# A change to a kernel

A Trainium2 kernel in raw Bass. Each change is traced through the code before it is run; then its result is given, and at the end why.

## The inputs

From the reference program:

~~~python
D_MODEL = 1024
BATCH = 1
SEQ = 512
DEPTH = 1
CTX_LEN = 256
GRID_W = 64
HEAD_DIM = 128
N_Q_HEADS = D_MODEL // HEAD_DIM
N_KV_HEADS = N_Q_HEADS // 4
GQA_GROUP = N_Q_HEADS // N_KV_HEADS
ROPE_AXIS_DIM = HEAD_DIM // 2
ROPE_THETA = 10000.0
Q_BLOCK = 128
CONV_DIM = D_MODEL
CONV_WIDTH = 31
PEER_HEADS = 8
PEER_N_KEYS = 128
PEER_EXPERTS = PEER_N_KEYS * PEER_N_KEYS
PEER_TOPK = 16
PEER_KEY_DIM = 256
PEER_HALF = PEER_KEY_DIM // 2
PEER_CHUNK = 128
N_MOD = 6
EPS = 1e-6
Q_W = N_Q_HEADS * HEAD_DIM
KV_W = N_KV_HEADS * HEAD_DIM
IN_SPLITS = (Q_W, Q_W + KV_W, Q_W + 2 * KV_W, Q_W + 2 * KV_W + 2 * CONV_DIM, Q_W + 2 * KV_W + 2 * CONV_DIM + D_MODEL)
IN_W = IN_SPLITS[-1] + D_MODEL
HEAD_DIM_2 = 64
MOBA_HEADS = D_MODEL // 128
MOBA_WIDTH = MOBA_HEADS * HEAD_DIM_2
DIFF_HEADS = D_MODEL // 256
DIFF_QK_WIDTH = DIFF_HEADS * 2 * HEAD_DIM_2
DIFF_VDIM = 2 * HEAD_DIM_2
DIFF_WIDTH = DIFF_HEADS * DIFF_VDIM
MIX_WIDTH = MOBA_WIDTH + DIFF_WIDTH
MOBA_BLOCK = 256
def setup_inputs(seed=0):
    out = dict(first_inputs(seed))
    for name, value in second_inputs(seed + 1).items():
        if name != "x":
            out[name + "_2"] = value
    return out
def setup_inputs(seed=0):
    import zlib
    import numpy as np
    out = dict(_drawn_inputs(seed))
    spreads = {}
    factors = {'ctx': 4.842,
     'b_mod': 3.986,
     'norm1_g': 3.053,
     'q_norm_g': 8.0,
     'k_norm_g': 8.0,
     'conv_b': 8.0,
     'conv_ln_g': 2.921,
     'conv_ln_b': 8.0,
     'norm_g_2': 4.241,
     'moba_q_norm_2': 8.0,
     'moba_k_norm_2': 8.0,
     'diff_q_norm_2': 7.897,
     'diff_k_norm_2': 8.0,
     'lambda_q1_2': 4.359,
     'lambda_k1_2': 3.419,
     'lambda_q2_2': 3.068,
     'lambda_k2_2': 8.0,
     'diff_subln_2': 24.776}
    for name, (base, spread) in spreads.items():
        noise = np.random.default_rng([zlib.crc32(name.encode()), seed]).standard_normal(out[name].shape)
        drawn = base * np.exp(spread * noise) if base else spread * noise
        out[name] = __import__('jax').numpy.asarray(drawn.astype(out[name].dtype))
    for name, factor in factors.items():
        out[name] = (out[name] * factor).astype(out[name].dtype)
    return out
~~~

## The kernel

This version passes the check below. Parts that the changes do not touch are left out, as marked.

~~~python
from collections import namedtuple
from contextlib import ExitStack
import numpy as np
import concourse.bass as bass
from concourse import mybir
F32 = mybir.dt.float32
F32R = mybir.dt.float32r
U32 = mybir.dt.uint32
ALU = mybir.AluOpType
ACT = mybir.ActivationFunctionType
AX = mybir.AxisListType.X
T = 512
# ... lines 13 to 16 left out
NRAW = 4
NRING = 5
MROW = 512
NG = 32
NPARK = 16
NT = 384
NGB = 7
NOH = 11
# ... lines 25 to 42 left out
def attention_jobs():
    jobs = [None] * 32
    for cb, n in zip(range(2, 8), (5, 10, 14, 19, 23, 28)):
        jobs[n], jobs[n + 1] = ("w_u", 8 + cb), ("w_u", cb)
    for m, n in zip(range(5, 16), (0, 2, 3, 8, 12, 13, 17, 18, 22, 26, 27)):
        jobs[n] = ("w_g", m)
    return jobs
EARLY = [("w_u", 8), ("w_u", 0), ("w_u", 9), ("w_u", 1)] + [("w_g", m) for m in range(5)]
def stream_plan():
    def mv(w, g):
# ... lines 53 to 61 stand in the diff
        for w, g in (("u", NPARK + m), ("v", m), ("v", NPARK + m)):
            p += [(w, 4 * g + j) for j in range(4)]
    for g in (0, 1, 2, 4, 5, 6, 3, 7):
        p += mv("w_in2", g)
    return p + mv("w_out2", 0) + mv("w_out2", 1)
PLAN = stream_plan()
CH = {key: n for n, key in enumerate(PLAN)}
RING = {}
for _n, _key in enumerate(PLAN):
    if _key[0] != "w_mod":
        RING[_n] = len(RING)
BY_RING = list(RING)
V_ORDER = [g for m in range(NPARK) for g in (m, NPARK + m)]
GATHERED = [0]
for _m in range(NPARK):
    for _n in range(12):
        _k = 2 if 4 <= _n < 8 else 1
        if _m == NPARK // 2 and _n < 4:
            _k = (0, 1, 1, 2)[_n]
        GATHERED.append(GATHERED[-1] + _k)
# ... lines 82 to 92 left out
def second_order():
    out = []
    kinds = [("m", n) for n in range(16)] + [("d", n) for n in range(16)]
    for n in range(36):
        if n >= 4:
            out.append((kinds[n - 4][0] + "C", kinds[n - 4][1]))
        if 3 <= n < 35:
            out.append((kinds[n - 3][0] + "B", kinds[n - 3][1], 0))
        if n < 32:
            out.append((kinds[n][0] + "A", kinds[n][1]))
        out += FILL.get(n, [])
        if 3 <= n < 19:
            out.append(("mB", n - 3, 1))
        if n in (32, 33, 34):
            out.append(("dD", n - 32))
    return out + [("dD", 3), ("dD", 4)]
SECOND = second_order()
def psum_plan():
    uses, n_full, n_free = {}, [0] * 8, [0] * 8
    def use(tag, b, reads=1, fulls=1):
        need = n_free[b]
        n_full[b] += fulls
        n_free[b] += reads
        uses[tag] = Use(b, n_full[b], need, n_free[b])
# ... lines 117 to 125 left out
    for n, key in enumerate(EARLY):
# ... lines 127 to 135 left out
    for n, job in enumerate(attention_jobs()):
        use(("t", n, 0), 4)
        use(("t", n, 1), 5)
        if n + 2 < 32:
            for i in range(2):
                use(("s", n + 2, i), 2 * (n % 2) + i)
        if job:
            use(("j", n), 6)
        if n >= 1 and (n - 1) % 2 == 1:
            use(("y", n - 1), 7, 2)
    use(("y", 31), 7, 2)
    use(("mu",), 4)
# ... lines 148 to 156 stand in the diff
    for k in range(8):
        use(("h2", k), k % 4)
    for i in range(2):
        use(("xt", i), 6 + i)
        use(("g2", i), 4 + i)
    for m in range(16):
        use(("pq", m), m % 4)
    for j in range(4 * NPARK):
        use(("pk", j), 4 + j % 2)
# ... lines 166 to 173 left out
    for g in range(NPARK, NG):
# ... lines 175 to 195 left out
        elif what in ("mA", "dA"):
# ... lines 197 to 199 left out
        elif what in ("mB", "dB"):
            use(("tp", what[0], n, step[2]), 2)
        elif what in ("mC", "dC"):
# ... lines 203 to 214 left out
def ring_plan():
    out, n_chunk = {}, 0
    def inner(n):
        nonlocal n_chunk
        n_chunk += 1
        out[n] = ("chunk", n_chunk)
    def last(key, tag):
        out[CH[key]] = (f"full{USES[tag].bank}", USES[tag].full)
    for n, key in enumerate(PLAN):
        w, i = key[0], key[1]
        if w == "w_mod":
# ... lines 226 to 233 left out
        elif w == "u":
            last(key, ("pk", i) if i < 4 * NPARK else ("du", i // 4, i % 4))
# ... lines 236 to 240 left out
        elif w in ("w_ao", "w_co", "w_o"):
            last(key, (w[2:] if w != "w_o" else "wo", i))
        elif w == "w_pq":
            last(key, ("pq", i))
        elif key in EARLY:
            last(key, ("e", EARLY.index(key)))
    for n, job in enumerate(attention_jobs()):
        if job:
            last(job, ("j", n))
    return out
USED = ring_plan()
# ... lines 252 to 258 stand in the diff
    _w = "lov" if _c in LOW_DVE else "lo"
    _n[_w] += 1
    LOW[_c] = (_w, _n[_w])
ROOTS = {name: n + 1 for n, name in enumerate(
    ["x", "ctx", "qn0", "qn1", "qn2", "kn", "qn3", "conv", "h20", "h21", "h22", "h23", "r1", "r2",
     "n0", "n1", "n2", "n3", "sub2", "sub3"])}
LOW_V = [1, 3, 5, 6, 7]
LOW_G = [0, 2, 4]
SIGNALS = (
    "vecs", "ident", "iota", "rows", "cos", "sin", "ctx", "x", "crow", "crow1", "modw0", "modw1", "modw2", "modw3", "modw4", "modw5", "modw6", "modw7",
    "raw0", "raw1", "raw2", "raw3", "pkg0", "pkg1", "pkg2", "sga", "sgc", "x1", "keys", "pk0", "pk1", "pk2",
    "wd0", "wd1", "early_g0", "early_w0", "early_w1",
    "ga0", "ga1", "ga2", "ga3", "ga4", "ga5", "ga6", "wg0", "wg1", "gt0", "fin_g", "mrow", "out",
    "hi", "lo", "lov", "chunk", "wmod",
    "var", "std",
    "dve", "ones", "cs", "xs", "neg", "pinv", "m1b", "m1c", "kn", "qn", "conv", "sub", "cn", "mg", "mRl", "cRv",
    "hcv", "hxv", "h2v", "h3v", "h2s", "top", "weigh", "oh", "prod", "prodl", "h3s", "yb", "xn",
    "neg2", "diag", "eid", "sp", "x2", "pmix", "mixd", "gated", "expin", "lamin",
# ... lines 277 to 283 stand in the diff
    with ctx:
        s = {n: ctx.enter_context(nc.semaphore("s_" + n)) for n in SIGNALS}
        for i in range(8):
            s[f"full{i}"] = ctx.enter_context(nc.semaphore(f"s_full{i}"))
        full = [s[f"full{i}"] for i in range(8)]
        free = [ctx.enter_context(nc.semaphore(f"s_free{i}")) for i in range(8)]
        bank = [ctx.enter_context(nc.psum_tensor(f"bank{i}", [128, 512], F32)) for i in range(8)]
        def at(name, kb, shape, dt=F32):
# ... lines 292 to 300 left out
        raw = at("raw", 8, [128, NRAW, 1024])
        Rh = at("Rh", 24, [128, NRING, 1024], F32R)
        Rl = at("Rl", 44, [128, NRING, 1024], F32R)
        XAh, XAl = at("XAh", 72, [128, 8, 512], F32R), at("XAl", 88, [128, 8, 512], F32R)
        XBh, XBl = at("XBh", 104, [128, 8, 512], F32R), at("XBl", 120, [128, 8, 512], F32R)
        XA, XB = (XAh, XAl), (XBh, XBl)
# ... lines 307 to 310 left out
        modw = [at(f"modw{i}", o, [128, 1024]) for i, o in enumerate(
# ... lines 312 to 329 left out
        pkg = [at(f"pkg{i}", FB + o, [128, 512]) for i, o in enumerate((58, 60, 34))]
        P1 = [at(f"P1_{i}", FB + o, [128, 768]) for i, o in enumerate((28, 31, 64))]
# ... lines 332 to 334 left out
        lt = [at(f"lt{i}", FB + 2 + 2 * i, [128, 512]) for i in range(4)]
# ... lines 336 to 361 left out
        pk = [at(f"pk{i}", FB + o, [128, NT]) for i, o in enumerate((34, 42, 68))]
# ... lines 363 to 367 left out
        ohA = at("ohA", FB + 60, [128, NOH, 128])
        ohB = at("ohB", FB + 65.5, [128, NOH, 128])
        ga = [at(f"ga{i}", o, [128, 1024])
              for i, o in enumerate((FB + 60, FB + 64, FB + 32, FB + 36, FB + 40, 128, 132))]
# ... lines 372 to 378 left out
        sq2 = [at(f"sq2_{i}", o, [128, 256]) for i, o in enumerate((FB + 70.5, 135))]
# ... lines 380 to 382 left out
        Pb = [at(f"Pb{i}", o, [128, 512]) for i, o in enumerate((FB + 62, FB + 64, FB + 66, FB + 68, 64, 66, 68, 70))]
# ... lines 384 to 411 left out
        JOB = {n: CH[job] for n, job in enumerate(jobs) if job}
        GATES = [("e", 4 + m) for m in range(5)] + [("j", n) for n, job in enumerate(jobs) if job and job[0] == "w_g"]
        GATE_OF = {n: int(job[1]) for n, job in enumerate(jobs) if job and job[0] == "w_g"}
# ... lines 415 to 417 left out
        for cb in range(8):
            for part, key in enumerate((("w_u", 8 + cb), ("w_u", cb))):
                GLU[cb, part] = ("e", EARLY.index(key)) if cb < 2 else ("j", jobs.index(key))
        def sync_program(e):
            made = 0
            def loads(upto):
                nonlocal made
                while made <= min(upto, len(PLAN) - 1):
                    n = made
                    if n >= NRAW:
                        if n - NRAW in MODS:
                            e.wait_ge(s["wmod"], MODS[n - NRAW])
                        else:
                            low, count = LOW[n - NRAW]
                            e.wait_ge(s[low], count)
                    e.dma_start(raw[:, n % NRAW, :], key_ap(PLAN[n])).then_inc(s[f"raw{n % NRAW}"], 16)
                    made += 1
# ... lines 435 to 444 left out
            for k in range(8):
                for i in range(2):
                    if k == 7 and i == 1:
                        e.wait_ge(s["ssq"], 4)
                    e.dma_start(modw[2 * k + i][:, :], a["w_mod"][8 * i + k]).then_inc(s[f"modw{k}"], 16)
                if k == 0:
                    e.dma_start(vecs[:, :], a["vecs"]).then_inc(s["vecs"], 16)
                if k in (1, 4):
                    loads(k // 4 * 2 + 1)
                if k == 3:
                    e.dma_start(cs[:, :, :], a["ctx"].rearrange("(b p) d -> p b d", p=128)).then_inc(s["ctx"], 16)
            e.wait_ge(s["ssq"], 6)
            e.dma_start(crow[:, 1, :], a["crow"][1].partition_broadcast(128)).then_inc(s["crow1"], 16)
            for n, key in enumerate(EARLY):
                loads(CH[key] + 4)
                if key[0] == "w_g":
                    store_gate(key[1])
            for n in range(32):
                if n in JOB:
# ... lines 464 to 470 stand in the diff
            e.dma_start(sga[:, :, :], gg[0:8].rearrange("m p t -> p m t")).then_inc(s["sga"], 16)
            loads(CH["w_ao", 7] + 1)
            e.dma_start(sgc[:, :, :], gg[8:16].rearrange("m p t -> p m t")).then_inc(s["sgc"], 16)
            loads(CH["w_o", 2])
# ... lines 475 to 482 stand in the diff
                loads(CH["u", j] + 4)
                store_parked(j)
            def load_weights(p, lo, hi, name):
                g = V_ORDER[p]
                e.dma_start(wg[p % 2][:, lo:hi, :], wd[lo:hi, :, 4 * g:4 * g + 4, :].rearrange("q i j t -> i q (j t)")
                            ).then_inc(s[name], 16)
            def load_parked(p, name):
                g = V_ORDER[p]
                e.dma_start(gt[0][:, :, :], gd[4 * g:4 * g + 4].rearrange("j p t -> p j t")).then_inc(s[name], 16)
            for q in range(12):
                loads(CH["u", 52 + q] + 4)
# ... lines 494 to 509 left out
            for m in range(NPARK):
                for j in range(4):
                    loads(CH["u", 4 * (NPARK + m) + j] + 4)
                for p in (2 * m + 2, 2 * m + 3):
                    if p < NG:
                        e.wait_ge(s["prod"], 4 * (p - 1))
                        load_weights(p, 0, 12, f"wg{p % 2}")
                        if p % 2 == 0:
                            if m == 0:
                                for sm, count in pk_stores(4 * NPARK):
# ... lines 520 to 522 left out
                    for j in range(4):
                        loads(CH["v", 4 * V_ORDER[p - 2] + j] + 4)
            loads(CH["v", 4 * NG - 1] + 4)
# ... lines 526 to 528 left out
            e.wait_ge(s["h3g"], 3)
            e.dma_start(mrow[:, :], a["mrow"]).then_inc(s["mrow"], 16)
            loads(len(PLAN) - 1)
# ... lines 532 to 538 left out
            for sm, count in pk_stores(4 * NPARK):
# ... lines 540 to 544 left out
        def tensor_program(e):
            def hold(tag):
                u = USES[tag]
                if u.need:
                    e.wait_ge(free[u.bank], u.need)
                return bank[u.bank], full[u.bank]
            def chunk(key):
                n = CH[key]
                low, count = LOW[n]
                e.wait_ge(s[low], count)
                r = RING[n] % NRING
                return Rh[:, r, :], Rl[:, r, :]
            def mm3(o, sh, sl, mh, ml, first, last):
                e.matmul(o, sh, mh, start=first, stop=False)
                e.matmul(o, sh, ml, start=False, stop=False)
                return e.matmul(o, sl, mh, start=False, stop=last)
# ... lines 561 to 565 left out
            def gemm_T(key, X, tag, ready=None, t0=0):
                hi, lo = chunk(key)
                o, done = hold(tag)
                for k in range(8):
                    if ready:
                        ready(k)
                    c = slice(k * 128, k * 128 + 128)
                    t = mm3(o[:, 0:T - t0], hi[:, c], lo[:, c], X[0][:, k, t0:T], X[1][:, k, t0:T], k == 0, k == 7)
                t.then_inc(done, 1)
            def gemm_tok_chunk(key, q, work, X_of, ready=None):
                hi, lo = chunk(key)
                for n, tag in enumerate(work):
                    X, tb = X_of[n]
                    if q == 0:
                        o, done = hold(tag)
                    else:
                        o, done = bank[USES[tag].bank], full[USES[tag].bank]
                    for kk in range(2):
# ... lines 584 to 586 left out
                        c = slice(kk * 512, kk * 512 + 512)
                        tok = slice(tb * 128, tb * 128 + 128)
                        t = mm3(o[:, :], X[0][:, k, tok], X[1][:, k, tok], hi[:, c], lo[:, c], k == 0, k == 7)
                    if q == 3:
                        t.then_inc(done, 1)
                    elif n == len(work) - 1:
                        t.then_inc(s["chunk"], 1)
            def turned(name, src, nb, ready):
                for k in range(8):
                    o, done = hold((name, k))
# ... lines 597 to 607 left out
            for g in range(2):
                for q in range(4):
                    gemm_tok_chunk(("w_qkv", g, q), q, [("q", g, tb) for tb in range(4)], [(XA, tb) for tb in range(4)],
                                   (lambda n, k: blocks("hx", k) if n == 0 else None) if g == 0 else None)
            turned("hc", cs, 2, cs_ready)
            for q in range(4):
                gemm_tok_chunk(("w_qkv", 2, q), q, [("v", n) for n in range(6)],
                               [(XA, tb) for tb in range(4)] + [(XB, tb) for tb in range(2)],
                               lambda n, k: blocks("hc", k) if n == 4 else None)
            for n, key in enumerate(EARLY):
                gemm_T(key, XA, ("e", n))
            for h in range(2):
                for i, n0, nn in ((0, 0, 4), (1, 4, 2)):
                    o, done = hold(("kT", h, i))
# ... lines 622 to 627 left out
            for h in range(8):
                o, done = hold(("qT", h))
# ... lines 630 to 634 left out
            def scores1(n):
# ... lines 636 to 639 left out
                for i, c0, w in ((0, 0, 512), (1, 512, 256)):
                    o, done = hold(("s", n, i))
                    e.matmul(o[:, 0:w], qT[:, h, qb * 128:(qb + 1) * 128], kT[:, h // 4, c0:c0 + w],
                             start=True, stop=True).then_inc(done, 1)
            def turn1(n):
                for i, k0, nk in ((0, 0, 4), (1, 4, 2)):
                    o, done = hold(("t", n, i))
# ... lines 647 to 652 left out
            def values1(n):
                h, half = n // 4, (n % 4) // 2
                o, done = hold(("y", n))
# ... lines 656 to 663 left out
            for n, job in enumerate(jobs):
# ... lines 665 to 667 left out
                if job:
                    gemm_T(job, XA, ("j", n))
# ... lines 670 to 672 left out
            def merge_att(cb):
                if cb == 0:
                    e.wait_ge(free[7], USES["y", 31].done)
                gemm_T(("w_ao", cb), XB, ("ao", cb))
            for cb in range(6):
                merge_att(cb)
            o, done = hold(("mu",))
            e.wait_ge(s["ones"], 1)
            for cb in range(8):
                e.wait_ge(s["conv"], cb + 1)
                t = e.matmul(o[:, :], ones[:, :], cout[:, cb, :], start=(cb == 0), stop=(cb == 7))
            t.then_inc(done, 1)
            merge_att(6)
            o, _ = hold(("var",))
            for cb in range(8):
                e.wait_ge(s["sqc"], cb + 1)
# ... lines 689 to 700 stand in the diff
                gemm_T(("w_o", cb), XB, ("wo", cb), merged_ready if cb == 0 else None)
            def add_T(name, y_, ready):
                for tb in range(4):
                    for i in range(2):
                        o, done = hold((name, tb, i))
                        if tb == 0 and i == 0:
                            ready()
                        for k in range(4):
                            t = e.transpose(o[:, k * 128:(k + 1) * 128], y_(4 * i + k, slice(tb * 128, (tb + 1) * 128)),
                                            ident[:, :])
                        t.then_inc(done, 1)
            def y1_ready():
                e.wait_ge(free[3], USES["wo", 7].done)
# ... lines 714 to 716 left out
            def turned_back(k):
                u = USES["h2", k]
                y = USES["xt", k // 4]
                if k % 4 == 0:
                    hold(("xt", k // 4))
# ... lines 722 to 727 left out
            for k in range(8):
                o, done = hold(("h2", k))
# ... lines 730 to 738 left out
            for m in range(16):
                gemm_T(("w_pq", m), XA, ("pq", m), (lambda k: blocks("h2", k)) if m == 0 else None)
                if m == 10:
                    e.wait_ge(s["diag"], 1)
                    for i in range(2):
                        o, done = hold(("g2", i))
# ... lines 745 to 748 left out
            def parked(j):
                hi, lo = chunk(("u", j))
                o, done = hold(("pk", j))
                for k in range(8):
                    c = slice(k * 128, k * 128 + 128)
                    t = mm3(o[:, 0:NT], hi[:, c], lo[:, c], XAh[:, k, 128:T], XAl[:, k, 128:T], k == 0, k == 7)
# ... lines 755 to 762 left out
            def scores2(tb):
# ... lines 764 to 766 left out
                for q in range(4):
                    o, done = hold(("sc", tb, q))
# ... lines 769 to 773 left out
            def by_pair(tb):
                o, done = hold(("bp", tb))
# ... lines 776 to 788 left out
            for q in range(12):
                steps = parked(52 + q)
                for t4 in range(8):
                    o, done = hold(("oh", q, t4))
                    for r in range(4):
                        tok = 32 * q + 4 * t4 + r
                        slot = tok % NOH
                        if r % 2:
                            e.wait_ge(s["ohA"], tok // 2 + 1)
                        e.wait_ge(s["oh"], tok + 1)
                        t = e.matmul(o[:, r * 128:(r + 1) * 128], ohA[:, slot, :], ohB[:, slot, :], start=True, stop=True)
                    t.then_inc(done, 1)
                    next(steps)
            def second(p, j):
                hi, lo = chunk(("v", 4 * V_ORDER[p] + j))
# ... lines 804 to 806 left out
                for tb in range(3):
                    o = [bank[2 * tb], bank[2 * tb + 1]]
                    if first:
                        for i in range(2):
                            hold(("y2", tb, i))
                    tok = slice(tb * 128, tb * 128 + 128)
                    for i in range(2):
                        e.matmul(o[i][:, :], XGh[:, x, tok], hi[:, 512 * i:512 * i + 512], start=first, stop=False)
                    for i in range(2):
                        e.matmul(o[i][:, :], XGh[:, x, tok], lo[:, 512 * i:512 * i + 512], start=False, stop=False)
                    for i in range(2):
                        t = e.matmul(o[i][:, :], XGl[:, x, tok], hi[:, 512 * i:512 * i + 512], start=False, stop=last)
                        if last:
                            t.then_inc(full[2 * tb + i], 1)
                if not last:
                    t.then_inc(s["chunk"], 1)
            for m in range(NPARK):
                for j in range(4):
                    gemm_T(("u", 4 * (NPARK + m) + j), XA, ("du", NPARK + m, j), t0=128)
# ... lines 826 to 831 left out
            def project(g, q):
                gemm_tok_chunk(("w_in2", g, q), q, [("pj", g, tb) for tb in range(4)], [(XA, tb) for tb in range(4)],
                               (lambda n, k: blocks("h3", k) if n == 0 else None) if g == 0 else None)
            def turn2(kind, blk):
                o, done = hold(("tu", kind, blk))
# ... lines 837 to 853 left out
            def turned_mixed(k):
                o, done = hold(("tm", k))
# ... lines 856 to 863 left out
            def out_chunk(g, q):
                gemm_tok_chunk(("w_out2", g, q), q, [("out", g, tb) for tb in range(4)],
                               [(XA, tb) for tb in range(4)], mixed_ready if g == 0 else None)
            n_ss = 0
            for step in SECOND:
# ... lines 869 to 875 left out
                elif what in ("mA", "dA"):
# ... lines 877 to 879 left out
                    for half in range(2):
                        o, done = hold(("ss", n_ss))
# ... lines 882 to 890 left out
                elif what in ("mB", "dB"):
# ... lines 892 to 894 left out
                    o, done = hold(("tp", what[0], n, half))
# ... lines 896 to 902 left out
                elif what == "mC":
                    j, qb = n // 4, n % 4
                    o, done = hold(("ap", "m", n))
# ... lines 906 to 915 left out
                elif what == "dC":
                    h, qb = n // 4, n % 4
                    o, done = hold(("ap", "d", n))
# ... lines 919 to 936 left out
        def scalar_program(e):
            split = 0
            def ahead(last):
                nonlocal split
                while split <= min(last, len(PLAN) - 1):
                    n = split
                    split += 1
                    if n in MODS:
                        continue
                    r = RING[n]
                    e.wait_ge(s[f"raw{n % NRAW}"], 16 * (n // NRAW + 1))
                    if r >= NRING:
                        read, count = USED[BY_RING[r - NRING]]
                        e.wait_ge(s[read], count)
                    e.activation(Rh[:, r % NRING, :], raw[:, n % NRAW, :], ACT.Copy).then_inc(s["hi"], 1)
# ... lines 952 to 954 left out
            def high(name, X, off, n, tmp, chunks=None):
                for k in range(8):
                    if chunks and k - 1 in chunks:
                        ahead(chunks[k - 1])
# ... lines 959 to 980 left out
            high("hx", XA, 0, 512, tmps1, {0: 1, 5: 3})
            e.wait_ge(s["crow1"], 16)
            e.activation(crow[:, 1, :], crow[:, 1, :], ACT.Silu).then_inc(s["sc"], 1)
            def queries(g):
                ahead(CH["w_qkv", g, 3] + 3)
# ... lines 986 to 1002 left out
            ahead(CH["w_qkv", 2, 0])
# ... lines 1004 to 1006 left out
            for q in range(4):
                ahead(CH["w_qkv", 2, q] + 3)
                if q in (1, 3):
                    queries_norm((q + 1) // 2)
            for n in range(6):
                u = USES["v", n]
                e.wait_ge(full[u.bank], u.full)
                if n == 5:
                    e.wait_ge(s["hcg"], 3)
# ... lines 1016 to 1034 left out
            for n, key in enumerate(EARLY):
                ahead(CH[key] + 3)
# ... lines 1037 to 1092 left out
            for n, job in enumerate(jobs):
# ... lines 1094 to 1098 left out
                if job:
                    ahead(JOB[n] + 3)
# ... lines 1101 to 1105 left out
                    values1(n - 1)
            values1(31)
            ahead(CH["w_ao", 2])
            e.wait_ge(s["sga"], 16)
            for m in range(8):
                e.activation(sga[:, m, :], sga[:, m, :], ACT.Sigmoid).then_inc(s["sgas"], 1)
            ahead(CH["w_ao", 7])
            for cb in range(8):
                e.wait_ge(s["sub"], cb + 1)
# ... lines 1115 to 1141 stand in the diff
            for b in range(4):
                u = USES["x1", b, 1]
                e.wait_ge(free[u.bank], u.done)
                if b:
                    e.wait_ge(s["sqd"], b)
                e.activation(jk2[:, :], x1[:, b, :], ACT.Square, accum_out=sml[:, 128 + 2 * b:129 + 2 * b]
                             ).then_inc(s["sqd"], 1)
                root(f"h2{b}", sml[:, 129 + 2 * b:130 + 2 * b])
            high("h2", XA, 0, 512, lu)
# ... lines 1151 to 1156 left out
            for m in range(16):
                ahead(CH["w_pq", m] + 4)
# ... lines 1159 to 1169 left out
            def park(j0, n):
                for j in range(j0, j0 + n):
                    ahead(CH["u", j] + 3)
# ... lines 1173 to 1199 left out
            for q in range(12):
                w = wb[q % 2]
                for t4 in range(8):
# ... lines 1203 to 1208 left out
                    if t4 == 0:
                        ahead(CH["u", 52 + q] + 3)
# ... lines 1211 to 1224 left out
            for m in range(NPARK):
                for j in range(4):
                    g = NPARK + m
                    ahead(CH["u", 4 * g + j] + 3)
                    if m == NPARK // 2 and j == 0:
# ... lines 1230 to 1238 left out
                for j in range(4):
                    ahead(CH["v", 4 * m + j] + 3)
# ... lines 1241 to 1245 left out
                for j in range(4):
                    ahead(CH["v", 4 * (NPARK + m) + j] + 3)
                    if m < NPARK - 1:
                        weighed(2 * m + 2, j)
            for b in range(4):
                e.wait_ge(s["x2"], b + 1)
                for i, v in enumerate((x1, yb)):
# ... lines 1253 to 1260 left out
            high("h3", XA, 0, 512, lu)
            def project(g, q):
                ahead(CH["w_in2", g, q] + 3)
# ... lines 1264 to 1291 left out
            def mixed_high(k):
# ... lines 1293 to 1297 left out
                e.activation(XAh[:, k, :], bank[u.bank][:, :], ACT.Copy).then_inc(s["tmh"], 1)
            n_ss = 0
            for step in SECOND:
# ... lines 1301 to 1360 left out
                elif what == "out":
                    ahead(CH["w_out2", 0, n] + 3)
            for k in range(4, 8):
                mixed_high(k)
            ahead(len(PLAN) - 1)
        def gpsimd_program(e):
            made = 0
            def lows(last):
                nonlocal made
                while made <= min(last, len(PLAN) - 1):
                    n = made
                    made += 1
                    if n in MODS or n in LOW_DVE:
                        continue
                    r = RING[n]
                    e.wait_ge(s["hi"], r + 1)
                    e.tensor_tensor(Rl[:, r % NRING, :], raw[:, n % NRAW, :], Rh[:, r % NRING, :].bitcast(F32),
                                    ALU.subtract).then_inc(s["lo"], 1)
            def low(name, X, off, n, tmp, chunks=None):
                for k in LOW_G:
                    if chunks and k - 1 in chunks:
                        lows(chunks[k - 1])
                    e.wait_ge(s[name + "h"], k + 1)
                    e.tensor_tensor(X[1][:, k, off:off + n], tmp[k % 4][:, 0:n], X[0][:, k, off:off + n].bitcast(F32),
                                    ALU.subtract).then_inc(s[name + "g"], 1)
            low("hx", XA, 0, 512, tmps1, {1: 1})
# ... lines 1387 to 1399 stand in the diff
            e.wait_ge(s["iota"], 16)
            e.wait_ge(free[6], USES["bp", 3].done)
            e.wait_ge(s["pk2"], 16 * len(range(2, 52, 3)))
            for tok in range(1, NT, 2):
                if tok >= NOH:
                    y = USES["oh", (tok - NOH) // 32, (tok - NOH) % 32 // 4]
                    e.wait_ge(full[y.bank], y.full)
                e.tensor_scalar(ohA[:, tok % NOH, :], iota[:, :], idx3[:, 0, tok:tok + 1], None, ALU.is_equal
                                ).then_inc(s["ohA"], 1)
# ... lines 1409 to 1425 left out
            e.wait_ge(s["ohA"], NT // 2)
            for sm, count in pk_stores(4 * NPARK):
# ... lines 1428 to 1433 left out
            lows(CH["v", 4 * NG - 1] + 2)
            low("h3", XA, 0, 512, lu)
            lows(len(PLAN) - 1)
        def vector_program(e):
# ... lines 1438 to 1454 left out
            def into_T(name, X, off, n, scl, sft, tmp, first=None):
                def low(k):
                    if k in LOW_V:
                        e.wait_ge(s[name + "h"], k + 1)
                        e.tensor_tensor(X[1][:, k, off:off + n], tmp[k % 4][:, 0:n],
                                        X[0][:, k, off:off + n].bitcast(F32), ALU.subtract).then_inc(s[name + "v"], 1)
# ... lines 1461 to 1516 left out
            into_T("hx", XA, 0, 512, a1, mod[:, 0:8, 0], tmps1, first_mods)
# ... lines 1518 to 1598 left out
            def modulation(m0, m1):
                for m in range(m0, m1):
                    n = CH["w_mod", m]
                    e.wait_ge(s[f"raw{n % NRAW}"], 16 * (n // NRAW + 1))
                    mod_row(raw[:, n % NRAW, :], 0, m).then_inc(s["wmod"], 1)
# ... lines 1604 to 1621 left out
                    ins = e.scalar_tensor_tensor(out=o, in0=g[:, j:j + 512], scalar=vec("taps", 31 * cb + j), in1=o,
                                                 op0=ALU.mult, op1=ALU.add)
                    if j < 30:
                        t = own(ins)
                    else:
                        ins.then_inc(s["conv"], 1)
                yield
            def all_taps():
                for cb in range(8):
# ... lines 1631 to 1636 stand in the diff
                    n_taps += 1
            def scores1(n):
                ks = sml[:, 104 + 8 * (n % 3):112 + 8 * (n % 3)]
                u0, u1 = USES["s", n, 0], USES["s", n, 1]
                e.wait_ge(full[u0.bank], u0.full)
                own(e.tensor_reduce(ks[:, 0:1], bank[u0.bank][:, :], AX, ALU.max))
                tap()
                e.wait_ge(full[u1.bank], u1.full)
                t = own(e.tensor_reduce(ks[:, 1:2], bank[u1.bank][:, 0:256], AX, ALU.max))
# ... lines 1646 to 1661 left out
            def values_low(n):
                u = USES["y", n]
                sl = (slice(None), n // 4, slice(((n % 4) // 2) * 256, ((n % 4) // 2) * 256 + 256))
                e.wait_ge(free[u.bank], u.done - 1)
                e.tensor_tensor(XBl[sl], bank[u.bank][:, 0:256], XBh[sl].bitcast(F32), ALU.subtract
# ... lines 1667 to 1686 left out
            def merge_att(cb):
                u = USES["ao", cb]
                e.wait_ge(full[u.bank], u.full)
                e.wait_ge(s["sgas"], cb + 1)
                e.tensor_tensor(sga[:, cb, :], sga[:, cb, :], bank[u.bank][:, :], ALU.mult).then_inc(free[u.bank], 1)
            for i in range(3):
                modulation(16 + 2 * i, 18 + 2 * i)
                while n_taps < 7 * 31 + (12, 22, 31)[i]:
                    tap()
                merge_att(i)
            u = USES["mu",]
            e.wait_ge(full[u.bank], u.full)
            e.tensor_scalar(mu[:, :], bank[u.bank][:, :], 1.0 / D, None, ALU.mult).then_inc(free[u.bank], 1)
            e.wait_ge(free[u.bank], u.done)
# ... lines 1701 to 1708 stand in the diff
            merge_att(5)
            e.wait_ge(s["std"], ROOTS["conv"])
# ... lines 1711 to 1726 stand in the diff
            for cb in range(8):
                u, y = USES["co", cb], USES["ao", cb]
                e.wait_ge(full[u.bank], u.full)
                e.wait_ge(s["sgcs"], cb + 1)
                e.tensor_tensor(sgc[:, cb, :], sgc[:, cb, :], bank[u.bank][:, :], ALU.mult).then_inc(free[u.bank], 1)
# ... lines 1732 to 1738 stand in the diff
            e.wait_ge(s["cRh"], 8)
            after(t_mod)
            for cb in range(8):
                u = USES["wo", cb]
                e.wait_ge(full[u.bank], u.full)
                e.tensor_scalar(cout[:, cb, :], bank[u.bank][:, :], mod[:, 16 + cb, 0:1], None, ALU.mult
                                ).then_inc(free[u.bank], 1)
                if cb < 6:
                    modulation(34 + cb, 35 + cb)
# ... lines 1748 to 1766 left out
            into_T("h2", XA, 0, 512, a2, mod[:, 24:32, 0], lu)
            modulation(40, 48)
# ... lines 1769 to 1778 left out
            def best16(a_, b_, last=None):
# ... lines 1780 to 1784 left out
                for i, r in enumerate(both):
                    after(t0[i])
                    t1.append(own(e.match_replace(r[1], r[2][:, 0:8], r[0], -3.0e38)))
# ... lines 1788 to 1790 left out
                for i, r in enumerate(both):
                    after(t1[i])
                    t3.append(own(e.max(r[2][:, 8:16], r[1])))
                for i, r in enumerate(both):
# ... lines 1795 to 1808 left out
            def topk_pairs(tb):
# ... lines 1810 to 1822 left out
                e.tensor_tensor(sel[:, 2, :].rearrange("p (h k) -> p h k", k=16), bv[:, :, :],
                                bv[:, :, 0:1].broadcast_to([128, 8, 16]), ALU.subtract).then_inc(s["expin"], 1)
                for j, (op, imm) in enumerate(((ALU.logical_shift_right, 4), (ALU.bitwise_and, 15))):
# ... lines 1826 to 1863 left out
            for q in range(12):
                for t4 in range(8):
                    if t4 == 5:
                        c = LATE[q]
                        r = RING[c]
                        e.wait_ge(s["hi"], r + 1)
                        e.tensor_tensor(Rl[:, r % NRING, :], raw[:, c % NRAW, :], Rh[:, r % NRING, :].bitcast(F32),
                                        ALU.subtract).then_inc(s["lov"], 1)
                    for r in range(4):
# ... lines 1873 to 1877 left out
                        if r % 2 == 0:
                            own(e.tensor_scalar(ohA[:, slot, :], iota[:, :], idx3[:, 0, tok:tok + 1], None, ALU.is_equal))
# ... lines 1880 to 1889 left out
                elif i == 0:
                    e.wait_ge(s["gt0"], 16 * (p // 2))
                else:
                    u = USES["du", V_ORDER[p], j]
                    e.wait_ge(free[u.bank], u.done)
                e.tensor_tensor(vq, vq, wg[i][:, :, 32 * j:32 * j + 32], ALU.mult).then_inc(s["prod"], 1)
            def product_low(p, j):
                i = p % 2
# ... lines 1898 to 1910 stand in the diff
                while taken < upto:
                    n = taken
                    taken += 1
                    v = ga[n % NGB][:, :]
                    if n == 0:
                        for i in range(2):
                            u = USES["xt", i]
                            e.wait_ge(free[u.bank], u.done)
# ... lines 1919 to 1926 left out
                    else:
                        e.wait_ge(s["sp"], n)
                        j = n - 128
                        if j == 0:
                            t = e.tensor_scalar(y0[:, :], v, act0[:, 0:1], None, ALU.mult)
                        else:
                            t = e.scalar_tensor_tensor(out=y0[:, :], in0=v, scalar=act0[:, j:j + 1], in1=y0[:, :],
                                                       op0=ALU.mult, op1=ALU.add)
# ... lines 1935 to 1941 stand in the diff
                        now = (2 * m + 1, n - 1)
                    else:
                        now = (2 * m + 2, n - 8) if n >= 8 and m < NPARK - 1 else None
                    if now:
                        product(*now)
                    gathered(GATHERED[12 * m + n] + 1)
                    if now:
                        product_low(*now)
# ... lines 1950 to 1962 left out
            for tb in range(3):
                for i in range(2):
                    u = USES["y2", tb, i]
                    h = slice(512 * i, 512 * i + 512)
# ... lines 1967 to 1991 left out
            into_T("h3", XA, 0, 512, vec("ng2", 0, 8), None, lu)
# ... lines 1993 to 2032 left out
            for n, (p, q) in enumerate((("lq1", "lk1"), ("lq2", "lk2"))):
# ... lines 2034 to 2038 left out
            t = own(e.tensor_tensor(lam[:, 4:5], lam[:, 3:4], lam[:, 2:3], ALU.subtract))
# ... lines 2040 to 2057 left out
            def mixed_low(k):
                u = USES["tm", k]
                e.wait_ge(s["tmh"], k + 1)
                e.tensor_tensor(XAl[:, k, :], bank[u.bank][:, :], XAh[:, k, :].bitcast(F32), ALU.subtract
# ... lines 2062 to 2172 left out
def kernel(**inp):
# ... lines 2174 to 2200 left out
    arr = {
# ... lines 2202 to 2208 left out
        "w_mod": f["w_mod"][0].T.reshape(48, 128, 1024),
# ... lines 2210 to 2212 left out
        "w_ao": stat(f["w_attn_o"][0]), "w_co": stat(f["w_conv_o"][0]), "w_o": stat(f["w_out"][0]),
        "w_pq": stat(f["peer_wq"][0]),
# ... lines 2215 to 2229 left out
    a["gd"] = nc.dram_tensor("gd", (4 * NPARK, 128, NT), F32).ap()
# ... lines 2231 to 2234 left out
~~~

## The check

Each version is built for the chip and then run in the instruction-level simulator with its race detector on. The run must end, and the outputs must be finite and agree with the reference within bounds. A version can fail by a data race, a semaphore race, a deadlock, NaN or inf, wrong values, a read of memory that it has not written, or a refusal by the build. The simulator fills memory that was never written with NaN and refuses most reads of bytes that still belong to an earlier tile.

## Change 1, to the kernel above

~~~diff
--- before.py
+++ after.py
@@ -53,9 +53,15 @@
         return [(w, g, q) for q in range(4)]
     p = mv("w_qkv", 0) + mv("w_qkv", 1) + mv("w_qkv", 2) + EARLY
     p += [job for job in attention_jobs() if job]
-    for i, w in enumerate(("w_ao", "w_co", "w_o", "w_pq")):
+    for m in range(8):
+        p += [("w_ao", m), ("w_mod", 16 + m)]
+    p += [("w_co", m) for m in range(4)]
+    for m, mods in zip(range(4, 8), ((24, 25), (26, 27), (28, 29), (30,))):
+        p += [("w_mod", n) for n in mods] + [("w_co", m)]
+    p.append(("w_mod", 31))
+    for i, w in enumerate(("w_o", "w_pq")):
         for m in range(8):
-            p += [(w, m), ("w_mod", 16 + 8 * i + m)]
+            p += [(w, m), ("w_mod", 32 + 8 * i + m)]
     p += [("w_pq", m) for m in range(8, 16)]
     p += [("u", j) for j in range(4 * NPARK)]
     for m in range(NPARK):
@@ -148,9 +154,10 @@
     use(("var",), 5, 1, 0)
     for cb in range(8):
         use(("ao", cb), (0, 1, 2, 3, 6, 7, 0, 1)[cb])
-    for w in ("co", "wo"):
-        for cb in range(8):
-            use((w, cb), cb % 4)
+    for cb in range(8):
+        use(("co", cb), (2, 3, 6, 7, 0, 1, 2, 3)[cb])
+    for cb in range(8):
+        use(("wo", cb), cb % 4)
     for tb in range(4):
         for i in range(2):
             use(("x1", tb, i), 4 + (2 * tb + i) % 4)
@@ -252,7 +259,7 @@
 MODS = {n: i + 1 for i, n in enumerate(n for n, key in enumerate(PLAN) if key[0] == "w_mod")}
 LATE = [CH["u", 52 + q] + 3 for q in range(12)]
 DENSE = CH["u", 4 * NPARK]
-LOW_DVE = set(LATE) | set(range(DENSE, DENSE + 12 * NPARK))
+LOW_DVE = {CH["w_co", m] for m in range(4)} | set(LATE) | set(range(DENSE, DENSE + 12 * NPARK))
 LOW = {}
 _n = {"lo": 0, "lov": 0}
 for _c in RING:
@@ -277,7 +284,7 @@
     "xtb",
     "actg", "pnorm", "sc", "ssq", "kst", "sq", "gb", "pexp", "sgas", "sgcs", "sqc", "cRh", "mRh", "hch", "hxh", "h2h", "h3h",
     "wexp", "prodh", "pexp2", "sil", "tmh", "lam", "ltv", "sqd",
-    "hcg", "hxg", "h2g", "h3g", "cRg", "ohA",
+    "hcg", "hxg", "h2g", "h3g", "ohA",
 )
 def build(nc, a, out):
     ctx = ExitStack()
@@ -464,7 +471,7 @@
                     loads(JOB[n] + 4)
                 if n in GATE_OF:
                     store_gate(GATE_OF[n])
-            loads(CH["w_ao", 1] + 1)
+            loads(CH["w_ao", 2])
             for i in range(3):
                 e.wait_ge(s[f"pkg{i}"], 16 * PKG.count(i))
             e.wait_ge(free[7], USES["y", 31].done)
@@ -475,8 +482,7 @@
             e.wait_ge(s["mRl"], 8)
             e.dma_start(x1[:, :, :], a["x"].rearrange("(b p) d -> p b d", p=128)).then_inc(s["x1"], 16)
             loads(CH["w_o", 7] + 4)
-            e.wait_ge(s["cRv"], 4)
-            e.wait_ge(s["cRg"], 4)
+            e.wait_ge(s["cRv"], 8)
             e.dma_start(keys[:, :, :], a["keys"]).then_inc(s["keys"], 16)
             loads(CH["w_pq", 15] + 4)
             for j in range(52):
@@ -689,12 +695,19 @@
                 e.matmul(o[:, :], ones[:, :], lt[cb % 4][:, :], start=(cb == 0), stop=(cb == 7)).then_inc(s["ltv"], 1)
             merge_att(7)
             def conv_ready(k):
-                if k % 2:
-                    e.wait_ge(s["cRv"], k // 2 + 1)
-                else:
-                    e.wait_ge(s["cRg"], k // 2 + 1)
-            for cb in range(8):
-                gemm_T(("w_co", cb), XA, ("co", cb), conv_ready if cb == 0 else None)
+                e.wait_ge(s["cRv"], k + 1)
+            held = [hold(("co", cb)) for cb in range(4)]
+            for k in range(8):
+                conv_ready(k)
+                for cb in range(4):
+                    o, done = held[cb]
+                    hi, lo = chunk(("w_co", cb))
+                    c = slice(k * 128, k * 128 + 128)
+                    t = mm3(o[:, :], hi[:, c], lo[:, c], XAh[:, k, :], XAl[:, k, :], k == 0, k == 7)
+                    if k == 7:
+                        t.then_inc(done, 1)
+            for cb in range(4, 8):
+                gemm_T(("w_co", cb), XA, ("co", cb))
             def merged_ready(k):
                 e.wait_ge(s["mRl"], k + 1)
             for cb in range(8):
@@ -1115,27 +1128,24 @@
                 if cb >= 4:
                     e.wait_ge(s["ltv"], cb - 3)
                 e.activation(lt[cb % 4][:, :], cout[:, cb, :], ACT.Square).then_inc(s["sqc"], 1)
+            ahead(CH["w_co", 1])
             root("conv", rsd[:, :])
+            ahead(CH["w_co", 3])
             for cb in range(8):
                 i = cb % 4
                 e.wait_ge(s["cn"], cb + 1)
                 if cb >= 4:
-                    if cb % 2:
-                        e.wait_ge(s["cRv"], (cb - 4) // 2 + 1)
-                    else:
-                        e.wait_ge(s["cRg"], (cb - 4) // 2 + 1)
+                    e.wait_ge(s["cRv"], cb - 3)
                 e.activation(lt[i][:, :], cout[:, cb, :], ACT.Silu, bias=vec("lnb", cb), scale=vec("lng", cb)
                              ).then_inc(s["sil"], 1)
                 e.wait_ge(s["sil"], cb + 1)
                 e.activation(XAh[:, cb, :], lt[i][:, :], ACT.Copy).then_inc(s["cRh"], 1)
-                if cb == 3:
-                    ahead(CH["w_co", 0])
-            ahead(CH["w_co", 1])
+            ahead(CH["w_co", 4])
             e.wait_ge(s["sgc"], 16)
             for m in range(8):
                 e.activation(sgc[:, m, :], sgc[:, m, :], ACT.Sigmoid).then_inc(s["sgcs"], 1)
             for cb in range(8):
-                ahead(CH["w_co", cb] + 4)
+                ahead(min(BY_RING[RING[CH["w_co", cb]] + NRING], CH["w_o", 2]))
                 e.wait_ge(s["mg"], cb + 1)
                 e.activation(XBh[:, cb, :], sgc[:, cb, :], ACT.Copy).then_inc(s["mRh"], 1)
             ahead(CH["w_o", 7] + 4)
@@ -1387,13 +1397,6 @@
             lows(CH["w_qkv", 2, 0])
             low("hc", XB, 0, 256, tmps)
             lows(CH["w_ao", 7])
-            for cb in range(8):
-                if cb % 2 == 0:
-                    e.wait_ge(s["cRh"], cb + 1)
-                    e.tensor_tensor(XAl[:, cb, :], lt[cb % 4][:, :], XAh[:, cb, :].bitcast(F32), ALU.subtract
-                                    ).then_inc(s["cRg"], 1)
-                elif cb == 3:
-                    lows(CH["w_co", 0])
             lows(CH["w_o", 7] + 4)
             low("h2", XA, 0, 512, lu)
             lows(CH["u", 51] + 3)
@@ -1631,6 +1634,11 @@
                     yield from conv(cb)
             taps = all_taps()
             n_taps = 0
+            def low_half(c):
+                r = RING[c]
+                e.wait_ge(s["hi"], r + 1)
+                e.tensor_tensor(Rl[:, r % NRING, :], raw[:, c % NRAW, :], Rh[:, r % NRING, :].bitcast(F32),
+                                ALU.subtract).then_inc(s["lov"], 1)
             def tap():
                 nonlocal n_taps
                 if next(taps, True) is None:
@@ -1701,8 +1709,11 @@
             e.wait_ge(s["conv"], 8)
             for cb in range(8):
                 e.tensor_tensor(cout[:, cb, :], cout[:, cb, :], mu[:, :], ALU.subtract).then_inc(s["sub"], 1)
+            modulation(22, 24)
+            low_half(CH["w_co", 0])
             merge_att(3)
             merge_att(4)
+            low_half(CH["w_co", 1])
             u = USES["var",]
             e.wait_ge(s["ltv"], 8)
             variance("conv", rsd[:, :], bank[u.bank][:, :], D)
@@ -1711,16 +1722,25 @@
             e.reciprocal(rsd[:, :], rsd[:, :]).then_inc(free[u.bank], 1)
             e.wait_ge(free[u.bank], u.done)
             e.wait_ge(s["sub"], 8)
-            for cb in range(8):
+            def conv_normed(cb):
                 e.tensor_tensor(cout[:, cb, :], cout[:, cb, :], rsd[:, :], ALU.mult).then_inc(s["cn"], 1)
-                if cb % 2:
-                    e.wait_ge(s["cRh"], cb + 1)
-                    e.tensor_tensor(XAl[:, cb, :], lt[cb % 4][:, :], XAh[:, cb, :].bitcast(F32), ALU.subtract
-                                    ).then_inc(s["cRv"], 1)
-                    if cb == 1:
-                        modulation(22, 24)
-                    if cb in (3, 7):
-                        merge_att(6 + cb // 4)
+            def conv_low(cb):
+                e.wait_ge(s["cRh"], cb + 1)
+                e.tensor_tensor(XAl[:, cb, :], lt[cb % 4][:, :], XAh[:, cb, :].bitcast(F32), ALU.subtract
+                                ).then_inc(s["cRv"], 1)
+            conv_normed(0)
+            conv_normed(1)
+            low_half(CH["w_co", 2])
+            conv_normed(2)
+            conv_low(0)
+            low_half(CH["w_co", 3])
+            for cb in range(3, 8):
+                conv_normed(cb)
+                conv_low(cb - 2)
+            conv_low(6)
+            conv_low(7)
+            merge_att(6)
+            merge_att(7)
             modulation(24, 26)
             e.wait_ge(s["wmod"], 8)
             t_mod = mod_bias(16, 24, 0, n_own)
@@ -1732,7 +1752,7 @@
                 e.wait_ge(free[y.bank], y.done)
                 e.wait_ge(free[u.bank], u.done)
                 e.tensor_tensor(sgc[:, cb, :], sgc[:, cb, :], sga[:, cb, :], ALU.add).then_inc(s["mg"], 1)
-                modulation(26 + cb, 27 + cb)
+                modulation(*((26, 28), (28, 30), (30, 31), (31, 32), (32, 33), (33, 34), (34, 34), (34, 34))[cb])
                 e.wait_ge(s["mRh"], cb + 1)
                 e.tensor_tensor(XBl[:, cb, :], sgc[:, cb, :], XBh[:, cb, :].bitcast(F32), ALU.subtract
                                 ).then_inc(s["mRl"], 1)
@@ -1898,13 +1918,9 @@
                 e.wait_ge(s["prodh"], 4 * p + j + 1)
                 e.tensor_tensor(XGl[:, 4 * i + j, :], gt[i][:, j, :], XGh[:, 4 * i + j, :].bitcast(F32), ALU.subtract
                                 ).then_inc(s["prodl"], 1)
-            def low_half(n):
-                c = DENSE + n
-                r = RING[c]
-                if n < 12 * NPARK and c not in LATE:
-                    e.wait_ge(s["hi"], r + 1)
-                    e.tensor_tensor(Rl[:, r % NRING, :], raw[:, c % NRAW, :], Rh[:, r % NRING, :].bitcast(F32),
-                                    ALU.subtract).then_inc(s["lov"], 1)
+            def stage_low(n):
+                if n < 12 * NPARK and DENSE + n not in LATE:
+                    low_half(DENSE + n)
             taken = 0
             def gathered(upto):
                 nonlocal taken
@@ -1935,7 +1951,7 @@
                     t.then_inc(s["sp"], 1)
             for m in range(NPARK):
                 for n in range(12):
-                    low_half(12 * m + n + 2)
+                    stage_low(12 * m + n + 2)
                     if m == 0 and n < 8:
                         now = (1, n - 4) if n >= 4 else None
                     elif 1 <= n <= 4:
~~~

### Trace

1. Hunks in order.
- `stream_plan`: w_ao m alternates with w_mod 16+m. Then come w_co 0..3, then w_mod 24..31 among w_co 4..7. w_o and w_pq keep their shape.
- `psum_plan`: co goes to banks 2,3,6,7,0,1,2,3. wo stays on cb%4.
- `LOW_DVE` gains w_co 0..3, so their low halves count on `lov`.
- `cRg` leaves SIGNALS.
- Sync: `loads(CH["w_ao", 2])` goes one chunk further, and keys wait `cRv` 8.
- Tensor: co 0..3 interleaved over k in four held banks.
- Scalar: `ahead` calls moved, lt reuse waits only `cRv`.
- GpSimd: conv low block removed.
- Vector: general `low_half(c)`, `modulation(22, 24)` earlier, `conv_normed`/`conv_low` skewed, merge_att 6 and 7 last, new modulation table, `stage_low`.

2. Positions, with A = CH[w_ao,0] and R its ring number. ao m = A+2m, mod 16+m = A+2m+1, co0..3 = A+16..19, mod24/25 = A+20/21, co4 = A+22, mod26/27 = A+23/24, co5 = A+25, mod28/29 = A+26/27, co6 = A+28, mod30 = A+29, co7 = A+30, mod31 = A+31, wo0 = A+32. The old order also put w_o 0 at A+32, so later positions do not move. Rings: ao m = R+m, co m = R+8+m, wo m = R+16+m. w_mod keys stay ascending, so `MODS` counts match the order of `modulation`.

3. PSUM. Tensor order per bank agrees with the plan. Can the four holds up front block? They need the frees of ao2..ao5. Vector issues merge_att(3), (4) and (5) before `conv_normed(0)`, with no wait on a co result. co4 and co5 need the frees of ao6 and ao7, given after `conv_low(7)`, which needs nothing from co. The x1 uses of banks 6 and 7 count the new frees through `n_free`. The four open accumulation groups sit in four different banks; the Trainium skill (PSUM) says a first matmul's clear covers only its own bank, so no partial sum is lost.

4. Sync at `loads(CH["w_ao", 2])`: A+4 needs the low half of A. Is that produced before sync's later `free[7]` wait? Job 29 is A-1, and scalar runs `ahead(JOB[n] + 3)` = A+2, by which ao0 is split; ring R needs R-5, a job already finished. GpSimd is in `lows(CH["w_ao", 7])`. Closed.

5. Up to mu. Vector modulation(16,18) needs A+1 and A+3, both loaded. mod18 at A+5 needs mod16; mod21 at A+11 needs A+7, mod19. ao5 at A+10 needs ao3's low half, and its split needs ao0 full. Tensor reaches mu after ao0..5, banks 0,1,2,3,6,7. Vector writes mu and the eight `sub`. modulation(22,24) reads A+13 (needs A+9) and A+15 (needs A+11); A+14 between them needs ao5's low half. All are available.

6. Vector `low_half(CH["w_co", 0])` waits `hi`. Scalar must finish eight squares, whose `ltv` waits need tensor past ao6: bank 0 was freed by merge_att(0), and ao6's split needs ao1. Then `ahead(CH["w_co", 1])`: co0 needs raw A+16 (ao6 low) and ao3 full; co1 needs raw A+17 (mod22, consumed one line earlier) and ao4 full. Is `root("conv")` reached too early by scalar? co0 and co1 are split before it, so vector's `low_half(CH["w_co", 1])`, issued before `variance`, cannot wait behind root. This is the cycle the placement avoids.

7. After root, `ahead(CH["w_co", 3])`: co2 needs raw A+18 (ao7 low) and ao5 full; co3 needs raw A+19 (mod23 consumed) and ao6 full. Neither depends on `cn`. Vector's `low_half(CH["w_co", 2])` and co3 therefore close.

8. Skewed loop. Scalar cb=4 needs cn 5 and cRv 1. Vector's trip cb=3 gives cn 4, cRv 2; trip 4 gives cn 5, then conv_low(2) wants cRh 3. Trip 6: cn 7, then conv_low(4) wants cRh 5, and scalar 4 has cn 5 and cRv 1. Trip 7: cn 8, conv_low(5) wants cRh 6, which needs cn 6 and cRv 2. conv_low(7) wants cRh 8, which needs cn 8 and cRv 4. No cycle. For lt, slot i is rewritten at cb after cRv >= cb-3, exactly conv_low(cb-4) complete. The cRh wait inside that conv_low also covers scalar's own Copy from the slot.

9. XAl even blocks now come from vector. Who read XAl before? Tensor's job gemms, earlier than mu on a queue whose matmuls complete in order, as the Trainium skill (TensorE) states; vector waited full of mu. Tensor's `conv_ready(k)` waits cRv k+1, which implies cRh k+1, so both halves are written. Later GpSimd writes of XAl for h2 wait `h2h`, which comes through scalar after the co results were consumed.

10. Rl slots. Vector's write for co0 goes to slot (R+8)%5, last read by ao3. Scalar waited ao3 full before `hi`, and vector waits `hi`. co5, by GpSimd, reuses it after `hi`, which waited co0 full. Tensor's `chunk` asks lov 1..4; lov 4 comes after `conv_low(0)`, which does not wait on tensor's co results. Later `lov` users are the LATE chunks and then the dense ones, in the same order as `LOW`. The first `stage_low` index is 2, DENSE+2 = LATE[11], skipped as it was.

11. Merge loop, sync versus vector versus scalar. Before it, modulation(24,26) reads A+20, A+21, which need co0 and co1 low. Scalar `ahead(CH["w_co", 4])`: A+22 needs co2 low, ao7 full.
- cb 0: scalar wants co5 at A+25: needs mod25, and co0 full. Vector reads A+23 and A+24 (needs co3 low, mod24).
- cb 1: co6 at A+28 needs mod27, and A+26 needs co4 low, A+27 mod26. Vector takes A+26, A+27.
- cb 2: co7 at A+30 needs mod28; A+29 needs co5 low; co2 full.
- cb 3: wo0 at A+32 needs co6 low, A+31 needs mod29; co3 full. Vector takes A+31.
- cb 4: wo1 at A+34 needs co7 low, A+33 mod30; co4 full.
- cb 5: wo2 at A+36 needs wo0 low, A+35 mod31; co5 full. Vector takes A+35 (mod33).
- cb 6, 7: `min(..., CH["w_o", 2])` adds nothing, and (34, 34) is empty. That cap matters: sync stops at A+36 until mRl 8.
Each modulation stands before vector's `mRh` wait, so scalar's `ahead` in the next trip is served. The table ends at 34, where `modulation(34 + cb, 35 + cb)` begins.

12. Is mod_bias(16, 24) still behind its rows? `wmod` 8 is mod23, issued earlier. The body of `mod_row` and its scratch are left out; the same function runs both before mu and after this place.

13. Keys: `cRv` 8 now covers all lt reads that cRv 4 and cRg 4 covered. All printed uses of cRg are removed. Raw reuse for co0..3 waits `lov`, after both scalar's and vector's reads. No operand shape or engine legality changes: VectorE does the same SBUF subtraction as elsewhere.

14. Balance. No ordering gap or cycle appears in the printed lines. The riskiest new access is vector's `low_half` into Rl while scalar approaches root; it closes by `ahead(CH["w_co", 1])` before `root("conv", rsd[:, :])` and by the `hi` wait. What remains is scratch aliasing in omitted lines. The forecast is a pass.

Verdict before the run: it passes the check (chance of passing: 88 in 100).

### Result

The version passed the check. It also gave the right result on a Trainium2 chip.

## Why change 1 passed

A near version deadlocked:

~~~text
DeadlockException: Deadlock detected!
simulate(): machine quiescent with 30 timeline(s) still parked — deadlock:
  core 0 I-11109: parked on SemWait { wait: SyncWait { sync_type: semaphore, id: 150, ant_name: Some("s_hi"), wait_mode: sem_ge_imm, wait_value: Some(64), wait_reg: None }, receive_overhead_ns: 35 }
  core 0 I-15150: parked on SemWait { wait: SyncWait { sync_type: semaphore, id: 171, ant_name: Some("s_mRl"), wait_mode: sem_ge_imm, wait_value: Some(7), wait_reg: None }, receive_overhead_ns: 29 }
[cut]
~~~

From that version to this one:

~~~diff
--- before.py
+++ after.py
@@ -1146,5 +1146,5 @@
                 e.activation(sgc[:, m, :], sgc[:, m, :], ACT.Sigmoid).then_inc(s["sgcs"], 1)
             for cb in range(8):
-                ahead(BY_RING[RING[CH["w_co", cb]] + NRING])
+                ahead(min(BY_RING[RING[CH["w_co", cb]] + NRING], CH["w_o", 2]))
                 e.wait_ge(s["mg"], cb + 1)
                 e.activation(XBh[:, cb, :], sgc[:, cb, :], ACT.Copy).then_inc(s["mRh"], 1)
~~~

The tightest place is the merge loop, where the streams stop for each other. Sync runs `loads(CH["w_o", 2])` and then waits `s["mRl"]` for 8 before it loads any more chunks. Scalar must therefore not ask for a chunk past w_o 2 inside the loop.

With ring numbers counted from 0 in `PLAN` order, w_co 0 to 7 are 52 to 59 and w_o 0 to 7 are 60 to 67. `BY_RING[RING[CH["w_co", cb]] + NRING]` is w_o 2 at cb 5, but w_o 3 (ring 63) at cb 6.

In the near version Scalar would wait at cb 6 for the raw data of w_o 3. It stands before its `mg` wait, so the seventh `mRh` never comes. Vector then cannot give the seventh `mRl`, and Sync never reaches 8. The message fits: `s_hi` at 64 is the split of ring 63, most likely GpSimd's wait for the low half of w_o 3, and `s_mRl` at 7 is likely Tensor's `merged_ready(6)`. The printed message is cut and does not show Scalar's own wait.

`min(..., CH["w_o", 2])` makes cb 6 and 7 ask for nothing new, so `mRl` reaches 8 and Sync goes on. The rule comes from the code: an engine must not wait for a load queued behind a wait that needs that engine's later work.

The trace in hindsight. The forecast was right. Step 11 decided it: it walked the loop cb by cb and named both the cap and the `mRl` 8 stop it respects. It did not work out what the uncapped call would request: w_o 3 at cb 6, w_o 4 at cb 7.

Steps 6 and 7 closed the other possible cycle, `low_half` behind `root`, and the pass agrees. Step 12 rested on the left-out body of `mod_row`, and step 14 left scratch aliasing in omitted lines open. The simulator's pass shows neither failed in that run, and the chip run gave the right result.

To carry over. When a look-ahead on one engine is reworked, compute its furthest request in each loop trip and compare it with the last load the issuing queue makes before a wait that needs this loop's later trips.
